# A change to a kernel

A Trainium2 kernel in raw Bass. Each change is traced through the code before it is run; then its result is given, and at the end why.

## The inputs

From the reference program:

~~~python
D_MODEL = 2048
BATCH = 1
SEQ = 256
DEPTH = 2
N_MIXERS = 4
HEAD_DIM = 128
GROUP_WIDTH = D_MODEL // N_MIXERS
MIX_WIDTH = N_MIXERS * GROUP_WIDTH
N_HEADS = GROUP_WIDTH // HEAD_DIM
Q_BLOCK = 128
ROPE_THETA = 10000.0
RMS_EPS = 1e-6
NEG_INF = -1e30
CMP_LEN = 32
CMP_STRIDE = 16
CMP_HIDDEN = HEAD_DIM
SEL_LEN = 64
SEL_TOPN = 16
WINDOW = 512
FORCED_BONUS = 1e6
MLA_Q_RANK = 384
MLA_KV_RANK = 128
MLA_NOPE = 128
MLA_ROPE = 64
MLA_V = 128
IN_WIDTH = sum(width for _, width in IN_SPLITS)
DEPTH_2 = 1
HEAD_DIM_2 = 64
A_HEADS = 8
A_WIDTH = A_HEADS * HEAD_DIM_2
DILATED_PAIRS = ((128, 1), (512, 4), (2048, 16))
B_WIDTH = 512
CONV_WIDTH = 31
C_Q_HEADS = 16
C_KV_HEADS = 2
C_WIDTH = C_Q_HEADS * HEAD_DIM_2
C_WINDOW = 128
MIX_WIDTH_2 = A_WIDTH + B_WIDTH + C_WIDTH
IN_WIDTHS = (A_WIDTH, A_WIDTH, A_WIDTH,
             B_WIDTH, B_WIDTH,
             C_WIDTH, C_KV_HEADS * HEAD_DIM_2, C_KV_HEADS * HEAD_DIM_2)
IN_WIDTH_2 = sum(IN_WIDTHS)
BLOCK = 128
EPS = 1e-6
def setup_inputs(seed=0):
    out = dict(first_inputs(seed))
    for name, value in second_inputs(seed + 1).items():
        if name != "x":
            out[name + "_2"] = value
    return out
def setup_inputs(seed=0):
    import zlib
    import numpy as np
    out = dict(_drawn_inputs(seed))
    spreads = {}
    factors = {'nsa_cmp_pos_k': 22.356,
     'nsa_cmp_pos_v': 6.719,
     'mla_q_norm_g': 8.0,
     'mla_kv_norm_g': 7.518,
     'norm1_g_2': 8.0,
     'a_q_g_2': 8.0,
     'a_k_g_2': 8.0,
     'conv_b_2': 25.149,
     'conv_ln_g_2': 45.393,
     'conv_ln_b_2': 43.131,
     'c_q_g_2': 8.0,
     'c_k_g_2': 8.0,
     'c_sinks_2': 149.316,
     'norm2_g_2': 6.082}
    for name, (base, spread) in spreads.items():
        noise = np.random.default_rng([zlib.crc32(name.encode()), seed]).standard_normal(out[name].shape)
        drawn = base * np.exp(spread * noise) if base else spread * noise
        out[name] = jnp.asarray(drawn.astype(out[name].dtype))
    for name, factor in factors.items():
        out[name] = (out[name] * factor).astype(out[name].dtype)
    return out
~~~

## The kernel

This version passes the check below. Parts that the changes do not touch are left out, as marked.

~~~python
from contextlib import ExitStack
import numpy as np
import concourse.bass as bass
from concourse import mybir
P = 128
F32 = mybir.dt.float32
F32R = mybir.dt.float32r
BF16 = mybir.dt.bfloat16
ALU = mybir.AluOpType
ACT = mybir.ActivationFunctionType
AX = mybir.AxisListType.X
LAYERS = 2
DM = 2048
T = 256
# ... lines 15 to 28 left out
GN = 512
RAW_SLOTS = 4
SPLIT_SLOTS = 4
SLOT_UNITS = 4
PARTS = 8
BLOCKS = 4
OPERAND_ALIGN = 2048
# ... lines 36 to 64 left out
FEATURE_PAIRS = {"sb_q": (0, 1), "sb_k": (0, 1), "fox_q": (1, 0), "fox_k": (1, 0)}
# ... lines 66 to 69 left out
class Unit:
    def __init__(self, weight, pieces, kts, layout, pair, operand, ktiles, first, last):
        self.weight, self.pieces, self.kts, self.layout = weight, pieces, kts, layout
        self.pair, self.operand, self.ktiles, self.first, self.last = pair, operand, ktiles, first, last
        self.n = sum(w for _, w in pieces)
# ... lines 75 to 80 stand in the diff
    def unit(name, pieces, g, layout, j):
        source, pieces = ("w_small", ((0, N_SMALL),)) if name == "nsa_win_small" else (weight, pieces)
        return Unit(source, pieces, (2 * j, 2 * j + 1), layout, g % 2, "x", KT, j == 0, j == KT // 2 - 1)
    def features_unit(c0, half, pair, j):
        return Unit(weight, ((c0 + half * GN // 2, GN // 2),), range(4 * j, 4 * j + 4), "f", pair, "x", KT,
                    j == 0, j == KT // 4 - 1)
    units = []
# ... lines 88 to 94 left out
def output_unit(weight, g, pair, last_pair, first_pair=0):
# ... lines 96 to 98 left out
    units = [Unit("cmp_w1", ((0, 4 * HD),), (2 * j, 2 * j + 1), "cmp", None, "cmp",
                  CMP_STRIDE, j == 0, j == CMP_STRIDE // 2 - 1) for j in range(CMP_STRIDE // 2)]
    for first, slot in zip((0, SLOT_UNITS), CMP_SLOTS):
        slots[slot] = [u for pair in zip(slots[slot], units[first:first + SLOT_UNITS]) for u in pair]
# ... lines 103 to 105 left out
    units = [output_unit("w_out", g, pair, 7) for g in range(DM // GN) for pair in range(8)]
    units[6].after_mid = NG * 2
    for unit in units[-SEAM_UNITS:]:
        unit.by_rows = True
    return slots_of(units)
def output_slots_2():
    def passed(g, *pairs, of):
        return [output_unit("w_out_2", g, pair, of[-1], of[0]) for pair in pairs]
    early, both = (4, 5, 6, 7), (4, 5, 6, 7, 0, 1)
    late, last = (0, 1, 2, 3), (2, 3)
    slots = [passed(0, 4, 5, of=early), passed(0, 6, of=early), passed(0, 7, of=early) + passed(1, 4, 5, 6, of=early),
             passed(1, 7, of=early), passed(2, 4, 5, 6, 7, of=both), passed(3, 4, of=both),
             passed(3, 5, 6, 7, of=both), passed(2, 0, 1, of=both), passed(3, 0, 1, of=both),
             passed(0, 0, 1, of=late), passed(1, 0, 1, of=late), passed(0, 2, 3, of=late),
             passed(1, 2, 3, of=late), passed(2, 2, 3, of=last), passed(3, 2, of=last), passed(3, 3, of=last)]
# ... lines 121 to 132 left out
SLOTS_2 = slots_of(input_units("w_in_2", GROUPS_2)) + output_slots_2()
NSLOT_2 = len(SLOTS_2)
UNITS_2 = sum(len(s) for s in SLOTS_2)
def unit_of_2(slot, n):
# ... lines 137 to 145 stand in the diff
    def page(size, *names):
        nonlocal off
        for n in names:
            at[n] = off
        off += size
# ... lines 151 to 160 left out
    off = -(-off // OPERAND_ALIGN) * OPERAND_ALIGN
# ... lines 162 to 212 left out
    off = common_end
# ... lines 214 to 239 left out
    at["conv_wT"] = at["xn2"] + 15 * kb
    off = common_end
    page(44 * kb, "ah")
    page(44 * kb, "al")
# ... lines 244 to 249 stand in the diff
    with ExitStack() as ctx:
        at, end = pages(-(-nc.sbuf_base // 64) * 64)
        assert end <= nc.sbuf_usable_end, (end, nc.sbuf_usable_end)
        def sb(name, shape, dt=F32, where=None):
# ... lines 254 to 260 stand in the diff
        x = sb("x", [P, TB, DM])
        xs = sb("xs", [P, 2, KT, T], F32R, where="xh")
        xh, xl = xs[:, 0, :, :], xs[:, 1, :, :]
# ... lines 264 to 325 left out
        o_mix = {"sb": sb("o_sb", [P, TB, 512]), "nsa": sb("o_nsa", [P, TB, 512]),
                 "fox": sb("o_fox", [P, TB, 512]), "mla": sb("o_mla", [P, TB, 512])}
# ... lines 328 to 352 left out
        conv_sq, conv_stat = sb("conv_sq", [P, 4, T]), sb("conv_stat", [P, TB, P])
        conv_ms = nc.alloc_sbuf_tensor_at("conv_ms", [P, 2, TB], F32, offset=at["conv_stat"] + TB * P * 4)
        conv_raw = sb("conv_raw", [P, 512])
# ... lines 356 to 361 stand in the diff
        st = psum[:, 4:8, :].rearrange("p b c -> p (b c)")
        all_banks = psum[:, :, :].rearrange("p b c -> p (b c)")
        raw_loaded = [sem(f"raw_loaded{i}") for i in range(RAW_SLOTS)]
        cmp_raw_loaded = [sem(f"cmp_raw_loaded{i}") for i in range(CMP_RAW_SLOTS)]
        hi_done = sem("hi_done")
        lo_done = sem("lo_done")
        unit_used = sem("unit_used")
        stage_done = sem("stage_done")
        act_mid_done = sem("act_mid_done")
        dve_mid_done = sem("dve_mid_done")
        named = {}
        def s(name):
            if name not in named:
                named[name] = sem(name)
            return named[name]
# ... lines 377 to 403 left out
        def rows(weight, l):
            if weight in ("w_in", "w_out", "w_small", "cmp_w1"):
                return d[weight][bass.ds(l, 1), :, :].rearrange("a k n -> (a k) n")
            return d[weight][0, :, :]
# ... lines 408 to 412 left out
        class Place:
            def __init__(self, units, slots, loads, once, single):
                self.units, self.slots, self.loads, self.once, self.single = units, slots, loads, once, single
        layer_units = [unit for slot in LAYER_SLOTS for unit in slot]
        ring_units = [n for n, unit in enumerate(layer_units) if unit.layout != "cmp"]
        ring_number = {n: k for k, n in enumerate(ring_units)}
# ... lines 419 to 430 left out
        def after(units, slots):
            return Place(LAYERS * LAYER_UNITS + units, LAYERS * NSLOT + slots,
                         [LAYERS * LAYER_LOADS_RING + units // RAW_SLOTS] * RAW_SLOTS, 1, True)
        def raw_buffer(place, n, unit):
            if unit.layout == "cmp":
# ... lines 436 to 442 stand in the diff
            eng.sem_inc(wait_passed[name], 1)
        def shaped(buffer, unit):
            return buffer.rearrange("p a (b c) -> p (a b) c", b=2) if unit.layout == "f" else buffer
        def load_unit(sp, place, n, unit, src):
            if unit.layout == "cmp":
                j = cmp_units.index(n)
                if j < CMP_RAW_SLOTS:
                    sp.wait_ge(unit_used, SPLIT_SLOTS + place.units)
                else:
                    sp.wait_ge(lo_done, RAW_SLOTS + place.units + cmp_units[j - CMP_RAW_SLOTS] + 1)
            else:
                k = n if place.single else ring_number[n]
                before = k - RAW_SLOTS if place.single or k < RAW_SLOTS else ring_units[k - RAW_SLOTS]
                sp.wait_ge(lo_done, RAW_SLOTS + place.units + before + 1)
            stand_alone(sp, "sp")
            buffer, loaded, _ = raw_buffer(place, n, unit)
            buffer = shaped(buffer, unit)
            (c0, w), = unit.pieces
            sp.dma_start(buffer[:, 0:len(unit.kts), 0:w], src(unit, c0, w)).then_inc(loaded, 16)
        def split_high(place, n, unit):
            act = nc.scalar
            buffer, loaded, count = raw_buffer(place, n, unit)
            act.wait_ge(loaded, count)
            act.wait_ge(unit_used, place.units + n + 1)
            k = len(unit.kts)
            act.activation(shaped(wh[:, n % SPLIT_SLOTS], unit)[:, 0:k, 0:unit.n],
                           shaped(buffer, unit)[:, 0:k, 0:unit.n], ACT.Copy).then_inc(hi_done, 1)
        def split_low(place, n, unit):
            dve = nc.vector
            dve.wait_ge(hi_done, place.units + n + 1)
            k = len(unit.kts)
            buffer, _, _ = raw_buffer(place, n, unit)
            dve.tensor_tensor(out=shaped(wl[:, n % SPLIT_SLOTS], unit)[:, 0:k, 0:unit.n],
                              in0=shaped(buffer, unit)[:, 0:k, 0:unit.n],
                              in1=shaped(wh[:, n % SPLIT_SLOTS], unit)[:, 0:k, 0:unit.n].bitcast(F32),
                              op=ALU.subtract).then_inc(lo_done, 1)
        def multiply(place, n, unit, operand=None, pieces=None):
            pe = nc.tensor
            if unit.after_mid is not None:
                pe.wait_ge(act_mid_done, place.slots + unit.after_mid + 2)
                pe.wait_ge(dve_mid_done, place.slots + unit.after_mid + 2)
            if unit.after is not None:
                pe.wait_ge(s(unit.after), 1)
            if pieces is None:
                pe.wait_ge(lo_done, RAW_SLOTS + place.units + n + 1)
            slot = n % SPLIT_SLOTS
            if unit.layout == "cmp":
                for kk, b in enumerate(unit.kts):
                    o, lhsT = psum[0:2 * CMP_ROWS, 7, :], cmpT[:, b, 0:2 * CMP_ROWS]
                    pe.matmul(o, lhsT, wh[:, slot, kk, :], start=unit.first and kk == 0, stop=False)
                    ins = pe.matmul(o, lhsT, wl[:, slot, kk, :], start=False, stop=unit.last and kk == 1)
                ins.then_inc(unit_used, 1)
                return
            ah_, al_ = operands[operand or unit.operand]
            out_ = acc[unit.pair]
            for kk, kt in enumerate(unit.kts):
                if pieces is not None:
                    pieces(kk)
                first = unit.first and kk == 0
                last = unit.last and kk == len(unit.kts) - 1
                hi_w, lo_w = (shaped(w[:, slot], unit)[:, kk, 0:unit.n] for w in (wh, wl))
                if unit.layout == "t":
                    for tb in range(TB):
                        tok = slice(tb * P, (tb + 1) * P)
                        o = out_[:, tb, 0:unit.n]
                        pe.matmul(o, ah_[:, kt, tok], hi_w, start=first, stop=False)
                        pe.matmul(o, ah_[:, kt, tok], lo_w, start=False, stop=False)
                        ins = pe.matmul(o, al_[:, kt, tok], hi_w, start=False, stop=last)
                else:
                    for j in range(2):
                        o, f = out_[:, j, :], slice(j * P, (j + 1) * P)
                        pe.matmul(o.rearrange("p (i t) -> p i t", i=2), hi_w[:, f], xs[:, :, kt, :], start=first,
                                  stop=False, skip_group_check=True)
                        ins = pe.matmul(o[:, 0:T], lo_w[:, f], xh[:, kt, :], start=False, stop=last,
                                        skip_group_check=True)
            ins.then_inc(unit_used, 1)
        def multiply_rows(place, n, unit, tb, between=None):
            ah_, al_ = operands[unit.operand]
            slot, tok, o = n % SPLIT_SLOTS, slice(tb * P, (tb + 1) * P), acc[unit.pair][:, tb, 0:unit.n]
            if tb == 0:
                nc.tensor.wait_ge(lo_done, RAW_SLOTS + place.units + n + 1)
            for kk, kt in enumerate(unit.kts):
                if kk and between is not None:
                    between()
                hi_w, lo_w = wh[:, slot, kk, 0:unit.n], wl[:, slot, kk, 0:unit.n]
# ... lines 528 to 532 left out
        def pe_last_rows(place, n, units, name, updates):
            for tb in range(TB):
                for j, unit in enumerate(units):
# ... lines 536 to 538 left out
                    if tb == 1:
                        ins.then_inc(unit_used, 1)
                if tb == 0:
                    ins.then_inc(s("first_rows"), 1)
        def pe_first_rows(place, name, updates, units):
# ... lines 544 to 547 left out
            for n, unit in enumerate(units):
                nc.tensor.wait_ge(s(name + "_operand"), rows_signal(place, 1, n))
                multiply_rows(place, n, unit, 1).then_inc(unit_used, 1)
            for _ in pe_turn_block(name, updates, 1):
                pass
        def pe_stage(place, h, stage):
            pe = nc.tensor
            pe.wait_ge(act_mid_done, place.slots + h + 1)
            pe.wait_ge(dve_mid_done, place.slots + h + 1)
            stand_alone(pe, "pe")
            if stage is nothing:
                pe.sem_inc(stage_done, 1)
            else:
                stage().then_inc(stage_done, 1)
        def act_mid(place, h, units, mid):
            act = nc.scalar
            act.wait_ge(unit_used, SPLIT_SLOTS + place.units + units)
            act.wait_ge(stage_done, place.slots + h + 2)
            stand_alone(act, "act")
            mid()
            act.drain().then_inc(act_mid_done, 1)
        def dve_mid(place, h, units, mid):
            dve = nc.vector
            dve.wait_ge(unit_used, SPLIT_SLOTS + place.units + units)
            dve.wait_ge(stage_done, place.slots + h + 2)
            stand_alone(dve, "dve")
            mid()
            dve.drain().then_inc(dve_mid_done, 1)
        def nothing():
# ... lines 577 to 669 left out
        def pool_rstd(count, name, parts, sums=sq_sums, rstd=rstd):
# ... lines 671 to 679 left out
            pool.tensor_tensor(out=rstd[:, lo_:hi_], in0=sums[:, lo_:hi_],
                               in1=minus_half.to_broadcast([P, hi_ - lo_]), op=ALU.pow).then_inc(s(name + "_rstd"), 1)
# ... lines 682 to 763 left out
        def act_operand(place, name, part, updates=0):
# ... lines 765 to 768 left out
        def dve_operand(place, name, part, updates=0):
# ... lines 770 to 777 left out
        def act_first(place, name, updates, scratch, units):
# ... lines 779 to 782 left out
            else:
                act = nc.scalar
                act.wait_ge(raw_first, 16)
                act.activation(wh[:, 0, 0, :], raw[:, 0, 0, :], ACT.Copy).then_inc(first_high, 1)
# ... lines 787 to 789 left out
                act.wait_ge(raw_loaded[0], 16)
                act.activation(wh[:, 0, 1, :], raw[:, 0, 1, :], ACT.Copy).then_inc(hi_done, 1)
# ... lines 792 to 807 left out
        def dve_first(place, name, updates, units, update, last_group):
# ... lines 809 to 813 left out
            if not updates:
# ... lines 815 to 823 left out
                dve.wait_ge(hi_done, 1)
                first_low_part(1).then_inc(lo_done, 1)
# ... lines 826 to 866 left out
        def pe_first_units(place, units):
# ... lines 868 to 872 left out
            def first(kk):
                if kk == 0:
                    pe.wait_ge(s("first_operand"), 1)
                else:
                    next(block_0)
                    pe.wait_ge(s("pre_operand"), 1)
                    pe.wait_ge(lo_done, RAW_SLOTS + 1)
            def second(kk):
                if kk == 0:
                    pe.wait_ge(s("pre_operand"), 2)
                    pe.wait_ge(lo_done, RAW_SLOTS + 2)
# ... lines 884 to 895 left out
        def act_mix_high(place, name, hi, kt0, bank):
            nc.scalar.activation(hi[:, kt0:kt0 + 4, :].rearrange("p k t -> p (k t)"),
                                 st[:, bank * 512:bank * 512 + 1024], ACT.Copy).then_inc(s(name + "_mix_high"), 1)
# ... lines 899 to 906 left out
        def ffn_place(i):
            a = after(UNITS_2, NSLOT_2)
            return Place(a.units + i * FFN_UNITS, a.slots + i * FFN_SLOTS,
# ... lines 910 to 923 stand in the diff
            def layer_src(l):
                return lambda unit, c0, w: weight_src(unit, l, c0, w)
            sp.dma_start(ident[:, :], d["c_ident"]).then_inc(ident_loaded, 16)
            def load_x(c0, c1, loaded):
                sp.dma_start(x[:, :, c0:c1], d["x"][0].rearrange("(b p) n -> p b n", p=P)[:, :, c0:c1])\
                    .then_inc(loaded, 16)
            def load_first():
                src = weight_src(LAYER_SLOTS[0][0], 0, *LAYER_SLOTS[0][0].pieces[0])
                load_x(0, 2 * P, x_first)
                sp.dma_start(raw[:, 0, 0:1, :], src[:, 0:1, :]).then_inc(raw_first, 16)
                sp.dma_start(raw[:, 0, 1:2, :], src[:, 1:2, :]).then_inc(raw_loaded[0], 16)
                load_x(2 * P, GN, x_loaded[0])
            for l in range(LAYERS):
                place = in_layer(l)
                for n in load_order():
# ... lines 939 to 944 left out
                    if l == 0 and n == PARTS - 1:
                        for dst, name in CONSTS[POOL_CONSTS:]:
                            sp.dma_start(dst, d[name]).then_inc(consts_loaded, 16)
            place, n = after(0, 0), 0
            for slot in SLOTS_2:
                for unit in slot:
                    load_unit(sp, place, n, unit, layer_src(0))
                    n += 1
            with sp.Fori(0, FFN_STEPS) as i:
                place = ffn_place(i)
# ... lines 955 to 967 stand in the diff
            sp.dma_start(out[P:T, 3 * GN:], x[:, 1, 3 * GN:]).then_inc(last_stored, 16)
            sp.wait_ge(out_stored, 16 * 3)
            sp.wait_ge(last_stored, 16 * 2)
        @block.gpsimd
        def _(pool):
            def load(dst, src, signal):
                pool.dma_start(dst, src, allow_slow_non_contiguous=True).then_inc(signal, 16)
# ... lines 975 to 978 left out
            for l in range(LAYERS):
                place = in_layer(l)
                def row(name):
# ... lines 982 to 984 left out
                pool.wait_ge(act_mid_done, place.slots + 1)
                pool.wait_ge(dve_mid_done, place.slots + 1)
                pool.wait_ge(stage_done, place.slots + 1)
                def load_bias(i):
                    off = 0
# ... lines 990 to 1011 left out
                for i in range(1, len(BIAS_GROUPS)):
                    pool.wait_ge(dve_mid_done, place.slots + 2 * BIAS_GROUPS[i - 1] + 3)
# ... lines 1014 to 1024 left out
            pool.wait_ge(act_mid_done, place.slots + 1)
            pool.wait_ge(dve_mid_done, place.slots + 1)
# ... lines 1027 to 1050 left out
            for i, g in ((0, 0), (0, 1), (1, 0)):
                pool.wait_ge(dve_mid_done, down_place(i).slots + g + 2)
# ... lines 1053 to 1055 left out
        def _(pe):
            pe.sem_inc(unit_used, SPLIT_SLOTS)
            pe.sem_inc(stage_done, 1)
            pe.wait_ge(ident_loaded, 16)
            for l in range(LAYERS):
# ... lines 1061 to 1232 left out
                def both(first, second):
# ... lines 1234 to 1283 left out
            def small_scores(qT, kT, first, mask):
                def place_product(parity, i, blk, start):
                    c = 2 * parity + i
                    half = slice(64 * parity, 64 * parity + 64)
                    c0, n = (c * T, T) if blk else (1024 + c * P, P)
# ... lines 1289 to 1318 left out
            def c_values(group):
                for kb in range(TB):
                    for parity in (0, 1):
                        o, c0 = value_rows(parity), (1024 + 2 * parity * P if kb else 2 * parity * T)
# ... lines 1323 to 1329 left out
            def a_values(first):
                for kb in range(TB):
                    for i in range(2):
                        for parity in (0, 1):
                            j, c = first + 2 * i + parity, 2 * parity + i
                            o, c0 = value_rows(parity)[:, i, :], (1024 + c * P if kb else c * T)
# ... lines 1336 to 1361 left out
            def both(first, second):
# ... lines 1363 to 1391 left out
            def turn_act():
                return pe_turn_mix(act_a, 0)
            def ffn_step(i, first):
                pl = ffn_place(i)
                for n, unit in enumerate(gate_up_units()):
# ... lines 1397 to 1403 left out
                    if n + 1 in FFN_SLOT_ENDS:
                        h = FFN_SLOT_ENDS.index(n + 1)
                        pe_stage(pl, h, turn_act if h == 0 and not first else nothing)
            ffn_step(0, True)
# ... lines 1408 to 1418 stand in the diff
                        pe.matmul(o, ah[:, kt, tok], hi_w, start=False, stop=False)
                        pe.matmul(o, ah[:, kt, tok], lo_w, start=False, stop=False)
                        ins = pe.matmul(o, al[:, kt, tok], hi_w, start=False, stop=unit.last)
                        if tb:
                            ins.then_inc(unit_used, 1)
                    if tb == 0:
# ... lines 1425 to 1442 stand in the diff
            after_unit, after_signal = {}, {}
            act.wait_ge(ident_loaded, 16)
            act.activation(hid_pos, ident[:, 0:2], ACT.Copy)
            class Splits:
                def __init__(self, place, slots):
                    self.place, self.units = place, [unit for slot in slots for unit in slot]
                    self.n = len(slots[0]) + len(slots[1])
                def next(self):
                    n, self.n = self.n, self.n + 1
                    split_high(self.place, n, self.units[n])
                    after_unit.get(n, nothing)()
# ... lines 1454 to 1466 left out
            for l in range(LAYERS):
                place = in_layer(l)
                act_first(place, "pre", l, xn, LAYER_SLOTS[0] + LAYER_SLOTS[1])
                def latent_squares():
                    act.wait_ge(layer_loads, 16 * LAYER_LOADS * place.once)
                    act.activation(w_uq_hi[:, :, :].rearrange("p t n -> p (t n)"),
                                   w_uq[:, :, :].rearrange("p t n -> p (t n)"), ACT.Copy).then_inc(s("mla_high"), 1)
# ... lines 1474 to 1485 left out
                def latent_values_high():
                    act.activation(w_ukv_hi[:, :], w_ukv[:, :], ACT.Copy).then_inc(s("mla_high"), 1)
# ... lines 1488 to 1497 left out
                def hidden_silu():
                    both = st[:, 1536:1536 + 32].rearrange("p (i c) -> p i c", i=2)
# ... lines 1500 to 1551 left out
                def high(name, kt0):
# ... lines 1553 to 1592 left out
            def softmax(name, sink=False, divide=True):
# ... lines 1594 to 1599 left out
                act.wait_ge(s(name + "_factor"), 1)
                for blk, base, n in ((0, 1024, P), (1, 0, T)):
                    for h in range(4):
                        part = prob2[:, base + h * n:base + (h + 1) * n]
# ... lines 1604 to 1610 stand in the diff
            def conv_gate_sigmoid():
                for tb in range(TB):
                    ins = act.activation(tmp2[:, tb, :], acc[1][:, tb, :], ACT.Sigmoid, scale=x_rstd[:, tb:tb + 1])
                ins.then_inc(s("b_gate2"), 1)
# ... lines 1615 to 1626 left out
            def conv_high():
                act.activation(mh2[:, 4:8, :], conv_sq[:, :, :], ACT.Copy).then_inc(s("conv_high2"), 1)
# ... lines 1629 to 1648 left out
            slots_with_mids(splits, SLOTS_2, {
                0: lambda: (act.activation(ident_r[:, :], ident[:, :], ACT.Copy), act.wait_ge(block2_loads, 16 * BLOCK2_LOADS),
                            act.activation(count_hi[:, :], log_count[:, :], ACT.Copy).then_inc(s("count_hi2"), 1)),
# ... lines 1652 to 1681 left out
            def ffn_step(i, first):
                pl = ffn_place(i)
                for n, unit in enumerate(units):
# ... lines 1685 to 1693 left out
                    elif n == 7:
                        act_mid(pl, 0, FFN_SLOT_ENDS[0], nothing if first else lambda: act_turned(i))
                    elif n == 11:
                        act_mid(pl, 1, FFN_SLOT_ENDS[1], gate_part)
# ... lines 1698 to 1716 stand in the diff
                return dve.tensor_tensor(out=out_, in0=in0, in1=in1, op=op)
            def flat(t):
                return t.rearrange("p a b -> p (a b)")
            dve.sem_inc(lo_done, RAW_SLOTS)
            dve.sem_inc(dve_mid_done, 1)
# ... lines 1722 to 1750 left out
            class Splits:
                def __init__(self, place, slots):
                    self.place, self.units = place, [unit for slot in slots for unit in slot]
                    self.n = len(slots[0]) + len(slots[1])
                def next(self):
                    n, self.n = self.n, self.n + 1
                    split_low(self.place, n, self.units[n])
                    after_unit.get(n, nothing)()
# ... lines 1759 to 1772 left out
            for l in range(LAYERS):
# ... lines 1774 to 1783 left out
                def features(name, dst, half):
                    pair, part = FEATURE_PAIRS[name][half], dst[:, 2 * half:2 * half + 2, :]
# ... lines 1786 to 1949 left out
                def low(name, kt0):
# ... lines 1951 to 1983 left out
                    14: lambda: (dve.tensor_copy(flat(o_mix["sb"][:, :, :]), st[:, 0:1024]),
                                 dve_scaled_out(o_mix["mla"], st[:, 1024:2048]),
                                 scaled_features("fox_q", fox_qT, 8, 0)),
# ... lines 1987 to 2058 left out
            def sinks_sum(name, divide=False):
# ... lines 2060 to 2070 left out
                tt(p1, p1, bc(factor[:, 4:8], T), ALU.mult)
                tt(p0, p0, bc(factor[:, 0:4], P), ALU.mult)
            def factors(name):
                dve.reciprocal(factor, den)
# ... lines 2075 to 2081 stand in the diff
            def dve_taps(n):
                dve.wait_ge(s("conv_h2"), 1)
                conv_taps(done[0], done[0] + n)
                done[0] += n
# ... lines 2086 to 2092 left out
            def conv_mean_square():
                dve.tensor_scalar(out=conv_ms[:, 0, :], in0=st[:, 1536:1536 + TB], scalar1=1.0 / 512, scalar2=EPS,
                                  op0=ALU.mult, op1=ALU.add).then_inc(s("conv_ms2"), 1)
# ... lines 2096 to 2116 left out
            def last_output():
                tt(x[:, :, 3 * GN:], acc[1], x[:, :, 3 * GN:], ALU.add).then_inc(x_ready, 1)
# ... lines 2119 to 2142 left out
                11: lambda: (sinks_max("c10", 8), head_sums("aq2", 512), mid_taps(11), sinks_sum("c10", True)),
                12: lambda: head_scale("aq2", 1, 512, split_heads(aqn)),
                13: lambda: (sinks_max("c14", 12), head_sums("ak2", 512), out_low("c10", 12), mid_taps(13),
                             sinks_sum("c14", True)),
                14: lambda: head_scale("ak2", 0, 512, split_heads(akn)),
                15: lambda: out_low("c14", 14),
                17: lambda: (softmax_max("a0"), mid_taps(17), softmax_sum("a0")),
                18: lambda: add_output(0),
                19: lambda: (softmax_max("a4"), out_low("a0", 0), add_output(1), mid_taps(19), softmax_sum("a4")),
# ... lines 2152 to 2175 left out
            def ffn_step(i, first):
                pl = ffn_place(i)
# ... lines 2178 to 2187 left out
                        dve_mid(pl, 1, FFN_SLOT_ENDS[1], nothing)
            ffn_step(0, True)
            with dve.Fori(1, FFN_STEPS) as i:
                ffn_step(i, False)
# ... lines 2192 to 2214 stand in the diff
    def rope(pos, half):
        inv = (np.float32(10000.0) ** (-np.arange(half, dtype=np.float32) / np.float32(half))).astype(np.float32)
        ang = pos.astype(np.float32)[:, None] * inv[None, :]
# ... lines 2218 to 2234 left out
    for low in (0, CMP_ROWS):
# ... lines 2236 to 2274 left out
~~~

## The check

Each version is built for the chip and then run in the instruction-level simulator with its race detector on. The run must end, and the outputs must be finite and agree with the reference within bounds. A version can fail by a data race, a semaphore race, a deadlock, NaN or inf, wrong values, a read of memory that it has not written, or a refusal by the build. The simulator fills memory that was never written with NaN and refuses most reads of bytes that still belong to an earlier tile. The race detector takes semaphore waits and drains, with what follows from them, as order. Queue order serves between TensorE's matmuls and transposes, except in the row-tile case below; on another engine it does not order a compute instruction's write after an earlier compute instruction's read, whatever the distance. It also counts as data races, when nothing orders them, two engines on one PSUM bank and 32-partition quadrant, reads included; two matmuls from different row tiles of one tiling mode into one bank and quadrant; and two Pool instructions in which different Q7 cores both read or both write the same 16 partitions, the cores being counted from each operand's start partition. A wait on an engine's compute instruction covers its earlier compute instructions. Most reads of SBUF or PSUM bytes last written under another tensor's name are refused, padding included.

## Change 1, to the kernel above

~~~diff
--- before.py
+++ after.py
@@ -75,6 +75,7 @@
         self.after_mid = None
         self.after = None
         self.by_rows = False
+        self.raw = self.part = None
 def slots_of(units):
     return [units[i:i + SLOT_UNITS] for i in range(0, len(units), SLOT_UNITS)]
 def input_units(weight, groups):
@@ -137,9 +138,55 @@
     return sum(len(s) for s in SLOTS_2[:slot]) + n
 FFN_STEPS = DFF // GN
 FFN_KT = DFF // P
-DOWN_KTS = [(2 * j, 2 * j + 1) for j in range(20)] + [(40 + j,) for j in range(4)]
-DOWN_UNITS = len(DOWN_KTS)
+SEVEN_PAIRS = (4, 7, 10, 13, 16, 19)
+SEVEN_BATCH = 3
+DOWN_MIDDLE = "CCCSCCSCCSCCSCCSCS"
+EIGHT_FIRST = 2
 LAST_ROWS = 4
+class DownPlan:
+    def __init__(self):
+        self.units, self.raws, self.released = [], [], []
+        eights = [pair for pair in range(20) if pair not in SEVEN_PAIRS]
+        first, middle = eights[:EIGHT_FIRST], iter(eights[EIGHT_FIRST:])
+        sevens = iter(range(len(SEVEN_PAIRS)))
+        for g in range(2):
+            for pair in first:
+                self.eight(g, (2 * pair, 2 * pair + 1), pair == first[0], False)
+        for kind in DOWN_MIDDLE:
+            if kind == "S":
+                self.seven(next(sevens))
+            else:
+                pair = next(middle)
+                for g in range(2):
+                    self.eight(g, (2 * pair, 2 * pair + 1), False, False)
+        self.last_seven_end = max(n for n, unit in enumerate(self.units) if unit.part is not None) + 1
+        self.halves_end = []
+        for g in range(2):
+            for j in range(LAST_ROWS):
+                self.eight(g, (40 + j,), False, j == LAST_ROWS - 1)
+            self.halves_end.append(len(self.units))
+        assert self.last_seven_end == len(self.units) - 2 * LAST_ROWS
+        assert len(self.units) % SPLIT_SLOTS == 0 and len(self.raws) % RAW_SLOTS == 0
+    def load(self, g, kts, released):
+        self.raws.append((g, kts))
+        self.released.append(released)
+        return len(self.raws) - 1
+    def eight(self, g, kts, first, last):
+        unit = Unit("w_down_2", ((0, GN),), kts, "t", g, "act", FFN_KT, first, last)
+        unit.raw = self.load(g, kts, len(self.units))
+        self.units.append(unit)
+    def seven(self, j):
+        pair, n = SEVEN_PAIRS[j], len(self.units)
+        kts = (2 * pair, 2 * pair + 1)
+        raws = [self.load(0, kts, n + 2), self.load(1, kts, n + 1)]
+        assert raws[0] % 2 == 0
+        for part, raw in enumerate((raws[0], raws[1], raws[0], None)):
+            unit = Unit("w_down_2", ((0, GN),), kts, "s", j, "act", FFN_KT, j == 0, j == len(SEVEN_PAIRS) - 1)
+            unit.part, unit.raw = part, raw
+            self.units.append(unit)
+DOWN = DownPlan()
+DOWN_UNITS = len(DOWN.units)
+SECOND_SUMS = 25
 def pages(base):
     kb = 1024
     at, off = {}, base
@@ -244,6 +291,11 @@
     at["xn3"] = at["al"]
     page(4 * kb, "silu")
     page(4 * kb, "act")
+    at["raw_more"] = at["raw"] - 2 * kb
+    at["sum_high"], at["sum_low"] = at["xh"], at["xh"] + 12 * kb
+    at["act_whole"] = at["mix_one"] = off
+    at["mix_two"] = off + 2 * kb
+    page(6 * kb, "act_whole_end")
     ffn_end = off
     return at, max(layers_end, block2_end, ffn_end)
 def build(nc, d, out):
@@ -254,7 +306,8 @@
             return nc.alloc_sbuf_tensor_at(name, shape, dt, offset=at[where or name])
         def sem(name):
             return ctx.enter_context(nc.semaphore(name))
-        raw = sb("raw", [P, RAW_SLOTS, 2, GN])
+        raw_more = sb("raw_more", [P, 1 + 2 * RAW_SLOTS, GN])
+        raw = raw_more[:, 1:, :].rearrange("p (s two) n -> p s two n", two=2)
         cmp_raw = sb("cmp_raw", [P, CMP_RAW_SLOTS, 2, GN], where="ml")
         wh = sb("wh", [P, SPLIT_SLOTS, 2, GN], F32R)
         wl = sb("wl", [P, SPLIT_SLOTS, 2, GN], F32R)
@@ -356,6 +409,11 @@
         ah, al = sb("ah", [P, FFN_KT, T], F32R), sb("al", [P, FFN_KT, T], F32R)
         xn3 = sb("xn3", [P, DM])
         silu, act_a = sb("silu", [P, TB, 512]), sb("act", [P, TB, 512])
+        n_sevens = len(SEVEN_PAIRS)
+        sum_high, sum_low = sb("sum_high", [P, n_sevens, 4, P], F32R), sb("sum_low", [P, n_sevens, 4, P], F32R)
+        sums = sb("sums", [P, n_sevens, 4, P], where="sum_low")
+        act_whole = sb("act_whole", [P, SEVEN_BATCH, 2, T])
+        mix_one, mix_two = sb("mix_one", [P, GN]), sb("mix_two", [P, GN])
         psum = ctx.enter_context(nc.psum_tensor("psum", [P, 8, 512], F32))
         acc = [psum[:, 0:2, :], psum[:, 2:4, :]]
         accf = [a.rearrange("p b c -> p (b c)") for a in acc]
@@ -436,7 +494,7 @@
                 j = cmp_units.index(n)
                 loads = (place.once - 1) * (len(cmp_units) // CMP_RAW_SLOTS) + j // CMP_RAW_SLOTS + 1
                 return cmp_raw[:, j % CMP_RAW_SLOTS], cmp_raw_loaded[j % CMP_RAW_SLOTS], 16 * loads
-            k = n if place.single else ring_number[n]
+            k = unit.raw if unit.raw is not None else n if place.single else ring_number[n]
             return raw[:, k % RAW_SLOTS], raw_loaded[k % RAW_SLOTS], 16 * (place.loads[k % RAW_SLOTS] + k // RAW_SLOTS + 1)
         wait_passed = {name: sem(f"{name}_wait_passed") for name in ("sp", "pe", "act", "dve", "pool")}
         def stand_alone(eng, name):
@@ -910,14 +968,64 @@
                          [q + i * (FFN_UNITS // RAW_SLOTS) for q in a.loads], 1, True)
         def down_place(i):
             a = after(UNITS_2 + FFN_STEPS * FFN_UNITS, NSLOT_2 + FFN_STEPS * FFN_SLOTS + 1)
-            return Place(a.units + i * 2 * DOWN_UNITS, a.slots + i * 2,
-                         [q + i * (2 * DOWN_UNITS // RAW_SLOTS) for q in a.loads], 1, True)
+            return Place(a.units + i * DOWN_UNITS, a.slots + i * 2,
+                         [q + i * (len(DOWN.raws) // RAW_SLOTS) for q in a.loads], 1, True)
         def gate_up_units():
             return [Unit(w, ((0, GN),), (2 * j, 2 * j + 1), "t", i, "x", KT, j == 0, j == KT // 2 - 1)
                     for i, w in enumerate(("w_gate_2", "w_up_2")) for j in range(KT // 2)]
-        def down_units(g):
-            return [Unit("w_down_2", ((0, GN),), kts, "t", g, "act", FFN_KT, j == 0, j == 23)
-                    for j, kts in enumerate(DOWN_KTS)]
+        def seven_number(i, unit):
+            return i * n_sevens + unit.pair
+        def seven_operands(unit):
+            a, b = unit.kts
+            hi, lo = slice(0, P), slice(P, T)
+            def of_sum(which):
+                return sum_high[:, unit.pair, which, :], sum_low[:, unit.pair, which, :]
+            return (((ah[:, a, hi], al[:, a, hi], 4), (ah[:, b, hi], al[:, b, hi], 0)),
+                    (of_sum(2) + (6,), of_sum(3) + (2,)),
+                    (of_sum(0) + (7,), (ah[:, b, lo], al[:, b, lo], 1)),
+                    (of_sum(1) + (5,),))[unit.part]
+        def multiply_seven(place, n, unit):
+            pe = nc.tensor
+            pe.wait_ge(lo_done, RAW_SLOTS + place.units + n + 1)
+            for k, (x_hi, x_lo, bank) in enumerate(seven_operands(unit)):
+                o, hi_w, lo_w = psum[:, bank, :], wh[:, n % SPLIT_SLOTS, k, :], wl[:, n % SPLIT_SLOTS, k, :]
+                first, last = unit.first and bank >= 4, unit.last and bank >= 4
+                pe.matmul(o, x_hi, hi_w, start=first, stop=False)
+                pe.matmul(o, x_hi, lo_w, start=False, stop=False)
+                ins = pe.matmul(o, x_lo, hi_w, start=False, stop=last)
+            ins.then_inc(unit_used, 1)
+        def seven_high(place, i, n, unit):
+            act = nc.scalar
+            if unit.part == 0:
+                return split_high(place, n, unit)
+            act.wait_ge(s("weight_sums"), 2 * seven_number(i, unit) + (2 if unit.part == 2 else 1))
+            if unit.part < 3:
+                return split_high(place, n, unit)
+            act.wait_ge(unit_used, place.units + n + 1)
+            act.activation(wh[:, n % SPLIT_SLOTS, 0, :], raw_more[:, 0, :], ACT.Copy).then_inc(hi_done, 1)
+        def seven_low(place, i, n, unit):
+            dve = nc.vector
+            if unit.part == 3:
+                dve.wait_ge(hi_done, place.units + n + 1)
+                dve.tensor_tensor(out=wl[:, n % SPLIT_SLOTS, 0, :], in0=raw_more[:, 0, :],
+                                  in1=wh[:, n % SPLIT_SLOTS, 0, :].bitcast(F32), op=ALU.subtract).then_inc(lo_done, 1)
+                return
+            split_low(place, n, unit)
+            if unit.part:
+                return
+            k = unit.raw
+            b11, b21, b12, b22 = (1 + 2 * (k % RAW_SLOTS) + j for j in range(4))
+            dve.wait_ge(raw_loaded[k % RAW_SLOTS + 1], 16 * (place.loads[k % RAW_SLOTS + 1] + k // RAW_SLOTS + 1))
+            dve.drain()
+            dve.tensor_tensor(out=raw_more[:, b11, :], in0=raw_more[:, b12, :], in1=raw_more[:, b11, :], op=ALU.subtract)
+            dve.drain()
+            dve.tensor_tensor(out=raw_more[:, 0:b12 + 1:b12, :],
+                              in0=raw_more[:, b22, :].unsqueeze(1).to_broadcast([P, 2, GN]),
+                              in1=raw_more[:, b11:b12 + 1:2, :], op=ALU.subtract)
+            dve.drain().then_inc(s("weight_sums"), 1)
+            dve.tensor_tensor(out=raw_more[:, b21, :], in0=raw_more[:, b21, :], in1=raw_more[:, 0, :],
+                              op=ALU.subtract)
+            dve.drain().then_inc(s("weight_sums"), 1)
         block = ctx.enter_context(nc.Block())
         @block.sync
         def _(sp):
@@ -955,13 +1063,15 @@
                 for n, unit in enumerate(gate_up_units()):
                     load_unit(sp, place, n, unit, lambda unit, c0, w: rows(unit.weight, 0).rearrange(
                         "(t p) n -> p t n", p=P)[:, unit.kts[0]:unit.kts[-1] + 1, bass.ds(i * GN, GN)])
-            with sp.Fori(0, 2) as i:
+            down_rows = d["w_down_2"][0, :, :].rearrange("(t p) n -> p t n", p=P)
+            for i in range(2):
                 place = down_place(i)
-                for g in range(2):
-                    for j, unit in enumerate(down_units(g)):
-                        load_unit(sp, place, g * DOWN_UNITS + j, unit, lambda unit, c0, w: rows(unit.weight, 0).rearrange(
-                            "(t p) n -> p t n", p=P)[:, unit.kts[0]:unit.kts[-1] + 1,
-                                                     bass.ds(i * (2 * GN) + g * GN, GN)])
+                for k, (g, kts) in enumerate(DOWN.raws):
+                    before = k - RAW_SLOTS if k < RAW_SLOTS else DOWN.released[k - RAW_SLOTS]
+                    sp.wait_ge(lo_done, RAW_SLOTS + place.units + before + 1)
+                    sp.dma_start(raw[:, k % RAW_SLOTS, 0:len(kts), :],
+                                 down_rows[:, kts[0]:kts[-1] + 1, (2 * i + g) * GN:(2 * i + g + 1) * GN])\
+                        .then_inc(raw_loaded[k % RAW_SLOTS], 16)
             sp.wait_ge(s("last_rows_ready"), 1)
             sp.dma_start(out[0:P, 3 * GN:], x[:, 0, 3 * GN:]).then_inc(last_stored, 16)
             sp.wait_ge(dve_mid_done, down_place(1).slots + 3)
@@ -1408,11 +1518,11 @@
             with pe.Fori(1, FFN_STEPS) as i:
                 ffn_step(i, False)
             def down_last(pl):
-                units = list(enumerate(down_units(1)))[DOWN_UNITS - LAST_ROWS:]
+                units = list(enumerate(DOWN.units))[DOWN_UNITS - LAST_ROWS:]
                 for tb in range(TB):
                     tok = slice(tb * P, (tb + 1) * P)
-                    for j, unit in units:
-                        n, (kt,) = DOWN_UNITS + j, unit.kts
+                    for n, unit in units:
+                        (kt,) = unit.kts
                         o, hi_w, lo_w = acc[1][:, tb, :], wh[:, n % SPLIT_SLOTS, 0, :], wl[:, n % SPLIT_SLOTS, 0, :]
                         if tb == 0:
                             pe.wait_ge(lo_done, RAW_SLOTS + pl.units + n + 1)
@@ -1425,18 +1535,28 @@
                         ins.then_inc(s("last_first_rows"), 1)
             for i in range(2):
                 pl = down_place(i)
-                for g in range(2):
-                    last_rows = LAST_ROWS if i == 1 and g == 1 else 0
-                    for j, unit in enumerate(down_units(g)[:DOWN_UNITS - last_rows]):
-                        if i == 0 and g == 0 and unit.kts[0] == FFN_KT - 4:
-                            pe.wait_ge(act_mid_done, down_place(0).slots + 1)
-                            pe.wait_ge(dve_mid_done, down_place(0).slots + 1)
-                        multiply(pl, g * DOWN_UNITS + j, unit)
-                        if i == 0 and g == 0 and j == SLOT_UNITS - 1:
-                            pe_stage(ffn_place(FFN_STEPS), 0, turn_act)
-                    if last_rows:
-                        down_last(pl)
-                    pe_stage(pl, g, nothing)
+                for n, unit in enumerate(DOWN.units[:DOWN_UNITS - LAST_ROWS * i]):
+                    if n == EIGHT_FIRST:
+                        pe.wait_ge(dve_mid_done, (ffn_place(FFN_STEPS) if i == 0 else pl).slots + 1)
+                    if unit.part is None:
+                        multiply(pl, n, unit)
+                    else:
+                        if unit.part == 0:
+                            if i == 0 and unit.pair == 0:
+                                pe.wait_ge(act_mid_done, down_place(0).slots + 1)
+                                pe.wait_ge(dve_mid_done, down_place(0).slots + 1)
+                            if i == 0 and unit.pair % SEVEN_BATCH == 0:
+                                pe.wait_ge(s("sums_low"), unit.pair // SEVEN_BATCH + 1)
+                            if i == 1 and unit.pair == 0:
+                                pe.wait_ge(s("sevens_added"), 1)
+                        multiply_seven(pl, n, unit)
+                    if i == 0 and n == SLOT_UNITS - 1:
+                        pe_stage(ffn_place(FFN_STEPS), 0, turn_act)
+                    if n + 1 == DOWN.halves_end[0]:
+                        pe_stage(pl, 0, nothing)
+                if i == 1:
+                    down_last(pl)
+                pe_stage(pl, 1, nothing)
         @block.scalar
         def _(act):
             act.sem_inc(act_mid_done, 1)
@@ -1604,7 +1724,7 @@
                         act.activation(part, part, ACT.Copy, scale=factor[:, blk * 4 + h:blk * 4 + h + 1])
             def out_high(name, kt0):
                 act.activation(mh2[:, kt0:kt0 + 2, :].rearrange("p k t -> p (k t)"), st[:, 1536:2048], ACT.Copy)\
-                    .then_inc(s(name + "_out_high"), 1)
+                    .then_inc(s("out_high2"), 1)
             def a_values_scaled():
                 for tb in range(TB):
                     act.activation(av[:, tb, :], acc[1][:, tb, :], ACT.Copy, scale=x_rstd[:, tb:tb + 1])
@@ -1698,19 +1818,29 @@
             ffn_step(0, True)
             with act.Fori(1, FFN_STEPS) as i:
                 ffn_step(i, False)
+            def sums_high(batch):
+                part = slice(batch * SEVEN_BATCH, (batch + 1) * SEVEN_BATCH)
+                act.wait_ge(s("sums_formed"), batch + 1)
+                act.activation(sum_high[:, part, :, :], sums[:, part, :, :], ACT.Copy).then_inc(s("sums_high"), 1)
             for i in range(2):
                 pl = down_place(i)
-                for n, unit in enumerate(down_units(0) + down_units(1)):
-                    split_high(pl, n, unit)
+                for n, unit in enumerate(DOWN.units):
+                    if unit.part is None:
+                        split_high(pl, n, unit)
+                    else:
+                        seven_high(pl, i, n, unit)
                     if i == 0 and n == SLOT_UNITS - 1:
                         act_mid(ffn_place(FFN_STEPS), -1, 0, nothing)
                     elif i == 0 and n == 2 * SLOT_UNITS - 1:
                         act_mid(ffn_place(FFN_STEPS), 0, SLOT_UNITS, lambda: act_turned(FFN_STEPS))
+                        sums_high(0)
+                    elif i == 0 and n == SECOND_SUMS:
+                        sums_high(1)
                     elif n == SLOT_UNITS - 1:
                         act_mid(pl, -1, 0, nothing)
-                    elif n == DOWN_UNITS + SLOT_UNITS - 1:
-                        act_mid(pl, 0, DOWN_UNITS, nothing)
-            act_mid(down_place(1), 1, 2 * DOWN_UNITS, nothing)
+                    elif n == DOWN_UNITS - 1:
+                        act_mid(pl, 0, DOWN.halves_end[0], nothing)
+            act_mid(down_place(1), 1, DOWN_UNITS, nothing)
         @block.vector
         def _(dve):
             def tt(out_, in0, in1, op):
@@ -2075,7 +2205,7 @@
                 dve.drain().then_inc(s(name + "_factor"), 1)
                 splits.next()
             def out_low(name, kt0):
-                dve.wait_ge(s(name + "_out_high"), 1)
+                dve.wait_ge(s("out_high2"), ("c00", "c04", "c10", "c14", "a0", "a4").index(name) + 1)
                 tt(ml2[:, kt0:kt0 + 2, :].rearrange("p k t -> p (k t)"), st[:, 1536:2048],
                    mh2[:, kt0:kt0 + 2, :].rearrange("p k t -> p (k t)").bitcast(F32), ALU.subtract)
             done = [0]
@@ -2192,23 +2322,78 @@
             def down_out(i, g):
                 part = slice((2 * i + g) * GN, (2 * i + g + 1) * GN)
                 tt(x[:, :, part], acc[g], x[:, :, part], ALU.add)
+            def form_sums(batch):
+                first, part = SEVEN_PAIRS[batch * SEVEN_BATCH], slice(batch * SEVEN_BATCH, (batch + 1) * SEVEN_BATCH)
+                step = SEVEN_PAIRS[1] - SEVEN_PAIRS[0]
+                chosen = slice(first, first + step * (SEVEN_BATCH - 1) + 1, step)
+                high, low = (a.rearrange("p (k two) t -> p k two t", two=2)[:, chosen, :, :].bitcast(F32)
+                             for a in (ah[:, :, :], al[:, :, :]))
+                tt(act_whole[:, :, :, :], high, low, ALU.add)
+                dve.drain()
+                a11, a21 = act_whole[:, :, 0, 0:P], act_whole[:, :, 0, P:T]
+                a12, a22 = act_whole[:, :, 1, 0:P], act_whole[:, :, 1, P:T]
+                tt(sums[:, part, 0, :], a21, a22, ALU.add)
+                tt(sums[:, part, 2, :], a11, a21, ALU.subtract)
+                dve.drain()
+                tt(sums[:, part, 1, :], sums[:, part, 0, :], a11, ALU.subtract)
+                dve.drain()
+                tt(sums[:, part, 3, :], a12, sums[:, part, 1, :], ALU.subtract)
+                dve.drain().then_inc(s("sums_formed"), 1)
+            def sums_rest(batch):
+                part = slice(batch * SEVEN_BATCH, (batch + 1) * SEVEN_BATCH)
+                dve.wait_ge(s("sums_high"), batch + 1)
+                tt(sum_low[:, part, :, :], sums[:, part, :, :], sum_high[:, part, :, :].bitcast(F32), ALU.subtract)\
+                    .then_inc(s("sums_low"), 1)
+            def add_sevens(i, piece):
+                left, right = (slice((2 * i + g) * GN, (2 * i + g + 1) * GN) for g in range(2))
+                both = slice(left.start, right.stop)
+                if piece == 0:
+                    dve.tensor_copy(out=mix_one[:, :], in_=psum[:, 4, :])
+                    dve.drain()
+                    tt(x[:, 0, left], mix_one[:, :], x[:, 0, left], ALU.add)
+                    tt(mix_two[:, :], psum[:, 5, :], mix_one[:, :], ALU.add)
+                    dve.drain()
+                elif piece == 1:
+                    tt(x[:, 0, right], mix_two[:, :], x[:, 0, right], ALU.add)
+                    tt(mix_one[:, :], psum[:, 6, :], mix_two[:, :], ALU.add)
+                    dve.drain()
+                elif piece == 2:
+                    row = x[:, 1, both].rearrange("p (g n) -> p g n", g=2)
+                    tt(row, mix_one[:, :].unsqueeze(1).to_broadcast([P, 2, GN]), row, ALU.add)
+                    dve.drain()
+                else:
+                    tt(x[:, :, right], psum[:, 7, :].unsqueeze(1).to_broadcast([P, 2, GN]), x[:, :, right], ALU.add)
+                    dve.drain().then_inc(s("sevens_added"), 1)
             for i in range(2):
                 pl = down_place(i)
-                for n, unit in enumerate(down_units(0) + down_units(1)):
-                    split_low(pl, n, unit)
+                for n, unit in enumerate(DOWN.units):
+                    if unit.part is None:
+                        split_low(pl, n, unit)
+                    else:
+                        seven_low(pl, i, n, unit)
                     if i == 0 and n == SLOT_UNITS - 1:
                         dve_mid(ffn_place(FFN_STEPS), -1, 0, up_part)
+                        form_sums(0)
                     elif i == 0 and n == 2 * SLOT_UNITS - 1:
                         dve_mid(ffn_place(FFN_STEPS), 0, SLOT_UNITS, lambda: act_low(FFN_STEPS))
+                        sums_rest(0)
+                    elif i == 0 and n == SECOND_SUMS - SLOT_UNITS:
+                        form_sums(1)
+                    elif i == 0 and n == SECOND_SUMS:
+                        sums_rest(1)
                     elif n == SLOT_UNITS - 1:
                         dve_mid(pl, -1, 0, lambda: down_out(0, 1))
-                    elif n == DOWN_UNITS + SLOT_UNITS - 1:
-                        dve_mid(pl, 0, DOWN_UNITS, lambda: down_out(i, 0))
+                    if DOWN.halves_end[0] <= n + 1 < DOWN_UNITS:
+                        if n + 1 == DOWN.halves_end[0]:
+                            dve.wait_ge(unit_used, SPLIT_SLOTS + pl.units + DOWN.last_seven_end)
+                        add_sevens(i, n + 1 - DOWN.halves_end[0])
+                    if n == DOWN_UNITS - 1:
+                        dve_mid(pl, 0, DOWN.halves_end[0], lambda: down_out(i, 0))
             def last_out(tb):
                 return tt(x[:, tb, 3 * GN:], acc[1][:, tb, :], x[:, tb, 3 * GN:], ALU.add)
             dve.wait_ge(s("last_first_rows"), 1)
             last_out(0).then_inc(s("last_rows_ready"), 1)
-            dve_mid(down_place(1), 1, 2 * DOWN_UNITS, lambda: last_out(1))
+            dve_mid(down_place(1), 1, DOWN_UNITS, lambda: last_out(1))
 def constants():
     bf16 = mybir.dt.np(BF16)
     i, j = np.arange(P)[:, None], np.arange(P)[None, :]
~~~

### Trace

1. Hunks in order.
 - `Unit` gains `raw`, `part`.
 - `DOWN_KTS` gives way to `DownPlan` (unit list, raw list, release list).
 - Pages: `raw_more` 2 KiB below `raw`, `sum_high`/`sum_low` over `xh`, `act_whole` with `mix_one`/`mix_two` over it, +6 KiB.
 - `raw` becomes a view of `raw_more` rows 1..8.
 - `raw_buffer` takes `unit.raw`.
 - `down_place` strides change; `multiply_seven`, `seven_high`, `seven_low` are added (banks 0-2, 4-7, semaphore `weight_sums`).
 - SP loads are unrolled over `DOWN.raws`.
 - `down_last`, then the PE, ACT and DVE down loops are rewritten; `sums_formed`, `sums_high`, `sums_low`, `sevens_added` are new.
 - `_out_high` semaphores merge into `out_high2`.

2. Plan by hand. Six pairs are sevens, 14 are eights: 2 first, 12 middle. `DOWN_MIDDLE` holds 12 C and 6 S, so both iterators end exactly. Units 0-3 are the first eights (0,1 with g=0; 2,3 with g=1), 4-9 CCC, S0 10-13, S1 18-21, S2 26-29, S3 34-37, S4 42-45, 46-47 C, S5 48-51, 52-55 g=0 halves, 56-59 g=1 halves. Units: 60; raws: 28+12+8 = 48. Both divide by 4, `last_seven_end` is 52 = 60-8, and every seven begins on an even raw. All asserts hold.

3. Is the algebra right? Slots k and k+1 hold b11,b21 and b12,b22 (rows 1+2(k%4)...+3). First subtraction: row b11 = b12-b11 = T1. The second has output rows `0:b12+1:b12`, that is 0 and b12, inputs b22 and rows b11,b12: row 0 = b22-T1 = T2, row b12 = b22-b12 = T3. The third: row b21 = b21-T2 = -T4. Activations: S1=a21+a22, S3=a11-a21, S2=S1-a11, S4=a12-S2, at indices 0,2,1,3.
 Products: part 0 gives a11b11 in bank 4, a12b21 in bank 0; part 1 S3T3 in 6, S4b22 in 2; part 2 S1T1 in 7, -a22T4 in 1; part 3 S2T2 in 5. `add_sevens`: C11 gets P1; x[0,right] gets U2=P1+P6; both halves of row 1 get U3=U2+P7; `x[:, :, right]` gets P5 for both token blocks. With P2, P3, -P4 already in banks 0, 2, 1, this is Winograd's form exactly. Values are right.

4. Accumulation flags. Banks 0-3 start at units 0 and 2 (`pair == first[0]`), before any seven; sevens write banks 0-2 with start=False and the halves' last unit stops all four. Banks 4-7 start at `j == 0` and stop at j == 5, each its own bank, so no `first_mm` clears another group's bits, the hazard the Trainium skill's PSUM page describes.

5. Raw-buffer order for S0 (n=10, slots k and k+1). ACT reads b11,b21, `hi_done`; DVE `split_low` waits it, reads, then drains before writing b11. The load of the second raw is awaited by `raw_loaded[k % RAW_SLOTS + 1]`. ACT part 1 waits `weight_sums` 1, by which T2 and T3 are drained; part 2 waits 2; part 3 reads row 0 after the earlier wait of 1. DVE meanwhile writes only b21 while ACT reads b12,b22: disjoint. Next seven overwrites row 0: DVE's part 3 waited `hi_done` for ACT's read, and the next part 0 drains DVE's own read. Count at S5, i=1: number 11, waits 23 and 24; total increments 24. It agrees.

6. Could the loader overwrite early? Raw 0 of a seven is released at n+2, raw 1 at n+1; the `lo_done` of those units follows ACT's read through `hi_done` and the drained DVE writes. Raw k waits raw k-4, always an earlier unit than its own, so no cycle, even for the pair that part 0 needs together. At i=1, k=0..3 wait the last four units of i=0, which are one raw each. `place.loads` steps by 48/4 = 12, matching 12 loads per slot. Only one load of a slot is in flight, so no different increments meet a wait.

7. PE against mids, i=0. Units 2,3 now write acc[1] early; `n == EIGHT_FIRST` waits `dve_mid_done` at ffn slots+1, the mid with `up_part`. That mid follows DVE split 3, which needs only `unit_used` of the earlier place, so it does not need PE's unit 2. Stage h=0 after n=3 turns `act_a`; mid 0 after split 7 needs four units. S0 at n=10 waits both mids at `down_place(0).slots + 1` = ffn slots+2, so ACT's and DVE's reads of the turn banks precede the writes to banks 4-7. For i=1, unit 2 waits `pl.slots + 1`, i.e. `down_out(0, 1)`; acc[0] was freed by mid 0, waited in `pe_stage(pl, 1, nothing)`.

8. Sums. `form_sums(0)` runs after the mid whose `unit_used` wait covers every gate/up matmul, so the `xh` bytes are free: 2 × 6·4·128·4 = 24 KiB inside 32. K-tiles 8..21 and 26..39 were written in earlier steps. S1's and S2's users are separated by drains. ACT writes `sum_high` after `sums_formed`; DVE subtracts in place, same bytes element for element, writing under `sum_low`; PE waits `sums_low` 1 at n=10 and 2 at n=34, while batch 1 is finished after split 25. Each batch touches its own part, so no name is mixed.

9. Is reading banks 4-7 guarded? At n=55 DVE waits `unit_used` at +52: all sevens used; their splits are long done, no cycle. Pieces 0..3 run at n=55..58; `mix_one` and `mix_two` are written before being read, and each piece drains. `act_whole` was last read before a drain. i=1's pair 0 waits `sevens_added` 1. Each VectorE instruction has at most one PSUM input. Then mid 0 at n=59 wants 56 units and stage 0, given after PE unit 55, which itself wants only mid -1. `down_last` needs splits up to 59; those want 56 units used. The end closes.

10. Stores: Pool's wait for (0,0) is after mid 0, hence after all `add_sevens(0)`; (0,1) after `down_out(0,1)`; (1,0) likewise; the last group's `last_out` follows mid 0's drain.

11. `out_high2`: six counts from one engine, waits 1..6 in the listed name order. The visible DVE order c10, c14, a0 agrees; ACT's calls and any PE wait on the old names are left out. What lies in the 2 KiB under `raw`, and the space limit, are also left out. Five semaphores are added and five removed, so the total is unchanged.

12. Weighing: no fault appears in the printed lines. The riskiest access is DVE rewriting weight rows in place between ACT reads; `dve.wait_ge(hi_done, place.units + n + 1)` in `split_low`, the drain, and `weight_sums` close it. Remaining doubt sits in the unseen page below `raw` and the unseen space total. The forecast is that the version passes.

Verdict before the run: it passes the check (chance of passing: 80 in 100).

### Result

The version passed the check. It also gave the right result on a Trainium2 chip.

## Why change 1 passed

A near version read memory that it had not written, or went out of bounds:

~~~text
RuntimeError: Attempt to read data for sbuf tensor raw_more_169 (id: 126) accessed memory that's potentially conflicting with
  - raw_49 (line 306, 
~~~

From that version to this one:

~~~diff
--- before.py
+++ after.py
@@ -307,5 +307,6 @@
         def sem(name):
             return ctx.enter_context(nc.semaphore(name))
-        raw = sb("raw", [P, RAW_SLOTS, 2, GN])
+        raw_more = sb("raw_more", [P, 1 + 2 * RAW_SLOTS, GN])
+        raw = raw_more[:, 1:, :].rearrange("p (s two) n -> p s two n", two=2)
         cmp_raw = sb("cmp_raw", [P, CMP_RAW_SLOTS, 2, GN], where="ml")
         wh = sb("wh", [P, SPLIT_SLOTS, 2, GN], F32R)
@@ -409,5 +410,4 @@
         xn3 = sb("xn3", [P, DM])
         silu, act_a = sb("silu", [P, TB, 512]), sb("act", [P, TB, 512])
-        raw_more = sb("raw_more", [P, 1 + 2 * RAW_SLOTS, GN])
         n_sevens = len(SEVEN_PAIRS)
         sum_high, sum_low = sb("sum_high", [P, n_sevens, 4, P], F32R), sb("sum_low", [P, n_sevens, 4, P], F32R)
~~~

The place that could most easily break is the naming of the weight buffer. `load_unit` and the new SP loop fill the ring through `raw`. `seven_low` then reads and rewrites the same rows through `raw_more`, and `split_high` reads the rewritten rows back through `raw`.

The deciding rule comes from the check: most reads of bytes last written under another tensor's name are refused. It holds here because there is one tensor: `raw_more = sb("raw_more", [P, 1 + 2 * RAW_SLOTS, GN])`, and `raw = raw_more[:, 1:, :].rearrange(...)` is only a view of rows 1 to 8.

The near version allocated `raw` and `raw_more` as two tensors over overlapping bytes. Its message reports a read for `raw_more_169` that conflicts with `raw_49`. The instruction is not named. Likely it is the first subtraction, whose input `raw_more[:, b12, :]` had been filled by DMA under `raw`.

The data hazards close separately. `split_low` waits on `hi_done` before the rows are overwritten, drains follow each rewrite, `weight_sums` gates ACT, and `DOWN.released` holds back each reload of a seven's rows. Banks 4 to 7 each carry one accumulation group with its own start, as the PSUM page asks. The chip run was right as well.

The trace in hindsight. The forecast was right. Steps 5 and 6 decided the data order, and steps 3 and 4 the algebra and the flags. Recounted: 60 units, 48 raws, sevens ending at 52, waits 23 and 24 for seven number 11, and 24 KiB of sums.

There is a gap. Step 1 records that `raw` becomes a view of `raw_more`, but no step tests the name under which the loaded rows are written and read, which is where the near version failed. Step 8 checks names only for the sums.

Step 11 left open the bytes under `raw`, the space limit and the unseen `out_high2` calls. The pass settles that the build accepts the layout and that the merged counts work.

To carry over. When a change adds a second way to address an existing buffer, check whether it is a view of one allocation or a second tensor over the same bytes. This check refuses most reads of bytes last written under the other name.
